# A change to a kernel

A Trainium2 kernel in raw Bass. Each change is traced through the code before it is run; then its result is given, and at the end why.

## The inputs

From the reference program:

~~~python
D_MODEL = 1024
BATCH = 1
SEQ = 512
DEPTH = 2
N_A_LAYERS = DEPTH // 2
N_B_LAYERS = DEPTH - N_A_LAYERS
EPS = 1e-6
GLA_HEADS = 4
GLA_DK = D_MODEL // 2
GLA_DV = D_MODEL
GLA_HK = GLA_DK // GLA_HEADS
GLA_HV = GLA_DV // GLA_HEADS
GLA_GATE_RANK = 16
GLA_GATE_NORM = 16.0
GLA_CHUNK = 64
GLA_IN = 2 * GLA_DK + 2 * GLA_DV + GLA_GATE_RANK
FOX_HD = 64
FOX_HEADS = D_MODEL // FOX_HD
FOX_QBLOCK = 128
FOX_FGATE_BIAS = 2.0
PEER_HEADS = 8
PEER_NKEYS = 128
PEER_EXPERTS = PEER_NKEYS * PEER_NKEYS
PEER_TOPK = 16
PEER_DQ = 256
PEER_TOKBLOCK = 128
kernel_name = "yoco_gla_fox_peer_adaln"
F32 = jnp.float32
_drawn_inputs = setup_inputs
def setup_inputs(seed: int = 0) -> dict:
    key = jax.random.key(seed)
    ks = jax.random.split(key, 21)
    def nrm(k, shape, scale):
        return jax.random.normal(k, shape, F32) * scale
    NA, NB, D = N_A_LAYERS, N_B_LAYERS, D_MODEL
    return {
        'x': nrm(ks[0], (BATCH, SEQ, D), 1.0),
        'c': nrm(ks[1], (BATCH, D), 1.0),
        'mod_w': nrm(ks[2], (DEPTH, D, 6 * D), 0.5 * D ** -0.5),
        'mod_b': nrm(ks[3], (DEPTH, 6 * D), 0.02),
        'gla_w_in': nrm(ks[4], (NA, D, GLA_IN), D ** -0.5),
        'gla_w_gate2': nrm(ks[5], (NA, GLA_GATE_RANK, GLA_DK), GLA_GATE_RANK ** -0.5),
        'gla_b_gate': nrm(ks[6], (NA, GLA_DK), 0.02),
        'gla_o_norm': 1.0 + nrm(ks[7], (NA, GLA_HV), 0.02),
        'gla_w_out': nrm(ks[8], (NA, GLA_DV, D), GLA_DV ** -0.5),
        'kv_mod_w': nrm(ks[9], (D, 2 * D), 0.5 * D ** -0.5),
        'kv_mod_b': nrm(ks[10], (2 * D,), 0.02),
        'fox_w_kvf': nrm(ks[11], (D, 2 * D + FOX_HEADS), D ** -0.5),
        'fox_b_f': FOX_FGATE_BIAS + nrm(ks[12], (FOX_HEADS,), 0.1),
        'fox_k_norm': 1.0 + nrm(ks[13], (FOX_HD,), 0.02),
        'fox_w_qg': nrm(ks[14], (NB, D, 2 * D), D ** -0.5),
        'fox_q_norm': 1.0 + nrm(ks[15], (NB, FOX_HD), 0.02),
        'fox_w_out': nrm(ks[16], (NB, D, D), D ** -0.5),
        'peer_w_q': nrm(ks[17], (DEPTH, D, PEER_HEADS * PEER_DQ), D ** -0.5),
        'peer_sub_keys': nrm(ks[18], (DEPTH, PEER_HEADS, 2, PEER_NKEYS, PEER_DQ // 2), (PEER_DQ // 2) ** -0.5),
        'peer_u': nrm(ks[19], (DEPTH, PEER_EXPERTS, D), D ** -0.5),
        'peer_v': nrm(ks[20], (DEPTH, PEER_EXPERTS, D), PEER_HEADS ** -0.5),
    }
def setup_inputs(seed=0):
    import zlib
    import numpy as np
    out = dict(_drawn_inputs(seed))
    spreads = {}
    factors = {'gla_b_gate': 4.718,
     'gla_o_norm': 3.425,
     'kv_mod_b': 5.52,
     'fox_b_f': 49.448,
     'fox_k_norm': 8.0,
     'fox_q_norm': 8.0}
    for name, (base, spread) in spreads.items():
        noise = np.random.default_rng([zlib.crc32(name.encode()), seed]).standard_normal(out[name].shape)
        drawn = base * np.exp(spread * noise) if base else spread * noise
        out[name] = jnp.asarray(drawn.astype(out[name].dtype))
    for name, factor in factors.items():
        out[name] = (out[name] * factor).astype(out[name].dtype)
    return out
~~~

## The kernel

This version passes the check below. Parts that the changes do not touch are left out, as marked.

~~~python
from contextlib import ExitStack
import concourse.bass as bass
from concourse import mybir
F32 = mybir.dt.float32
U32 = mybir.dt.uint32
U8 = mybir.dt.uint8
ALU = mybir.AluOpType
ACT = mybir.ActivationFunctionType
AX_X = mybir.AxisListType.X
P = 128
D = 1024
SEQ = 512
DC = D // P
HALF = 256
NHALF = SEQ // HALF
TBH = HALF // P
EPS = 1e-6
GLA_H, GLA_HK, GLA_HV, RANK = 4, 128, 256, 16
FOX_H, FOX_HD = 16, 64
# ... lines 20 to 39 left out
COL_ON = COL_BG + GLA_H
COL_KN = COL_ON + 2
COL_QN = COL_KN + 1
COL_BF = COL_QN + 1
NCOL = COL_BF + 1
K_ID, K_ONE, K_BD, K_NEG, K_ZERO, K_IOTA = 0, 128, 256, 384, 512, 640
NCONST = K_IOTA + 16
NSLOT = 8
PAIR = 2
# ... lines 49 to 55 stand in the diff
 negmax_ready p_ready pn_ready pt_ready fo_ready fsig_exp fgated
 act_chain dve_chain out_written""".split()
def build(nc, xt, wt, uv, cols, consts, masks, small, wgate, out):
    ctx = ExitStack()
    with ctx:
        def sb(name, shape, dt=F32):
            return ctx.enter_context(nc.sbuf_tensor(name, shape, dt))
# ... lines 63 to 69 left out
        wg2 = sb("wg2", [RANK, GLA_H * GLA_HK])
# ... lines 71 to 83 left out
        ncum = sb("ncum", [FOX_H, SEQ])
        kvmem = sb("kvmem", [P, 8192])
        tmp = sb("tmp", [P, 9216])
        def view(mem, at, *dims, dt=None):
            n = 1
            for d in dims:
                n *= d
            v = mem[:, at:at + n]
            if dt is not None:
                v = v.bitcast(dt)
            names = "abc"[:len(dims)]
            if len(dims) == 1:
                return v
            return v.rearrange(f"p ({' '.join(names)}) -> p {' '.join(names)}",
                               **{k: d for k, d in zip(names[1:], dims[1:])})
        g_q = view(tmp, 0, GLA_H, HALF)
        g_k = view(tmp, 1024, GLA_H, HALF)
        g_b = view(tmp, 2048, GLA_H * HALF)
        g_d = view(tmp, 3072, GLA_H * HALF)
        g_e = view(tmp, 4096, GLA_H * HALF)
        g_ql = view(tmp, 5120, GLA_H, HALF)
        g_kl = view(tmp, 6144, GLA_H, HALF)
        g_attn = view(tmp, 7168, TBH, GLA_H, P)
        g_kd = view(tmp, 8192, TBH, GLA_H, P)
        g_sq = view(tmp, 3072, DC, HALF)
        g_rs = view(tmp, 5120, GLA_H, HALF)
# ... lines 110 to 115 stand in the diff
        r_q = view(tmp, 0, HP, HALF)
        r_s = view(tmp, 4096, HP, NK)
        r_hot = view(tmp, 4096, NSEL, TOPK)
        r_cand = view(tmp, 6144, PH, TOPK * TOPK)
        r_v = view(tmp, 8192, HP, TOPK)
        r_i = view(tmp, 8448, HP, TOPK, dt=U32)
        r_if = view(tmp, 8704, HP, TOPK)
        r_ts = view(tmp, 8960, PH, TOPK)
        r_tc = view(tmp, 9088, PH, TOPK, dt=U32)
        r_hu = view(tmp, 6144, NSEL, dt=U32)
        r_hf = view(tmp, 6272, NSEL)
        r_sel = view(tmp, 6400, 2, NSEL)
        r_sum = view(tmp, 6656, PH)
        r_max = view(tmp, 6664, PH)
        f_hk = view(tmp, 0, DC, HALF)
        f_o = f_hk
        f_q = view(tmp, 2048, DC, HALF)
# ... lines 133 to 139 stand in the diff
        f_a = tmp[0:FOX_H, 8448:8448 + HALF]
        f_k = view(kvmem, 0, DC, SEQ)
        f_v = view(kvmem, 4096, SEQ // P, D)
        f_nm = sb("f_nm", [P, 2])
        f_sum = sb("f_sum", [P, 2])
        f_inv = sb("f_inv", [P, 2])
        acc = ctx.enter_context(nc.psum_tensor("acc", [P, 2, 512], F32))
        banks = [ctx.enter_context(nc.psum_tensor(f"bank{i}", [P, 512], F32)) for i in range(6)]
        sem = {n: ctx.enter_context(nc.semaphore(n)) for n in SEMS}
# ... lines 149 to 154 left out
        mod_rows = [kvmem[0:MR, 0:256], tmp[0:MR, 8192:8192 + 512], kvmem[0:MR, 0:1024]]
# ... lines 156 to 173 left out
        position = {}
        window = [0, 0]
        def full(eng, name):
            keep_up[eng.engine](position[name])
            b, _, n = fills[name]
            eng.wait_ge(bank_full[b], n)
        def taken(eng, name):
            keep_up[eng.engine](position[name])
            b, n, _ = fills[name]
            eng.wait_ge(bank_taken[b], n)
        keep_up = {}
        def bank_of(name):
            return banks[fills[name][0]]
        def freed(ins, name):
            ins.then_inc(bank_taken[fills[name][0]], 1)
# ... lines 189 to 200 left out
        def _(pe):
# ... lines 202 to 243 left out
            def fill_gap(steps):
                for _ in range(steps):
                    if begun[0] < window[1]:
                        step(begun[0])
            pace = [3.0]
            def bank(name, b):
# ... lines 250 to 253 left out
                position[name] = begun[0]
                return banks[b]
            def done(mm, name):
# ... lines 257 to 259 left out
                position[name] = begun[0]
# ... lines 261 to 283 left out
            def mods(name, b, first, count, at=0):
# ... lines 285 to 288 left out
                with pe.Fori(0, count // MR) as i:
                    for r in range(MR):
# ... lines 291 to 293 left out
                        for c in range(DC):
                            mm = pe.matmul(banks[b][0:MR, bass.ds(i * P + at, P)], cpad[:, c, MR - 1 - r:2 * MR - 1 - r],
# ... lines 296 to 300 left out
                position[name] = begun[0]
            def mod_columns(n, count, parts=("",)):
                for part in parts:
                    taken(pe, f"mod.{n}{part}")
                b = bank(f"modT.{n}", 3)
                for g in range(count // MR):
                    mm = pe.transpose(b[:, g * MR:(g + 1) * MR], mod_rows[n][:, g * P:(g + 1) * P], ident[0:MR, 0:MR])
# ... lines 308 to 314 stand in the diff
                    mm = pe.matmul(b[:, 0:HALF], ones, hT[:, c], start=c == 0, stop=c == DC - 1)
                done(mm, f"ms{n}")
                if key == ("gla", 0, 1):
                    mod_columns(2, 64, ("a", "b"))
                fill_gap(2)
                pe.wait_ge(sem["h_ready"], DC * (n + 1))
            def gla(key):
# ... lines 322 to 331 left out
                taken(pe, f"glow{g}")
# ... lines 333 to 338 left out
                for h in range(1, GLA_H):
                    project(t0 + h, f"q{g}.{h}", hT)
                for h in range(GLA_H):
# ... lines 342 to 344 left out
                for lev in range(8):
                    for w, name, tm in rest[2 * lev:2 * lev + 2]:
                        project(w, name, hT, tm)
                    if lev < 7:
                        pe.wait_ge(sem["ql_ready"], 8 * g + lev + 1)
                        pe.wait_ge(sem["kl_ready"], 8 * g + lev + 1)
                        ql, kl = g_ql, g_kl
                    else:
                        taken(pe, f"k{g}.3")
                        ql, kl = g_q, g_k
                    for tb in range(TBH):
                        ts = slice(tb * P, (tb + 1) * P)
                        b = bank(f"lev{g}.{lev}.{tb}", tb)
                        for h in range(GLA_H):
                            mm = pe.matmul(b[:, h * P:(h + 1) * P], kl[:, h, ts], ql[:, h, ts], start=True, stop=True)
                        done(mm, f"lev{g}.{lev}.{tb}")
                    weave(1.8)
                pe.wait_ge(sem["kl_ready"], 8 * (g + 1))
                for tb in range(TBH):
                    b = bank(f"kd{g}.{tb}", tb)
                    for h in range(GLA_H):
# ... lines 366 to 368 left out
                taken(pe, f"v{g}.7")
                pe.wait_ge(sem["ql_ready"], 8 * (g + 1))
                for tb in range(TBH):
                    block_no = TBH * g + tb
                    ts = slice(tb * P, (tb + 1) * P)
                    if block_no:
                        pe.wait_ge(sem["state_ready"], block_no)
# ... lines 376 to 387 left out
                    if block_no < NHALF * TBH - 1:
                        taken(pe, f"kd{g}.{tb}")
# ... lines 390 to 398 left out
                fill_gap(1)
                pe.wait_ge(sem["sqo_ready"], g + 1)
                for half in range(2):
                    name = f"mso{g}.{half}"
                    b = bank(name, half)
                    for h in (2 * half, 2 * half + 1):
                        for vc in range(2):
                            mm = pe.matmul(b[:, (h % 2) * HALF:(h % 2 + 1) * HALF], ones, g_sq[:, 2 * h + vc],
# ... lines 407 to 411 left out
                fill_gap(3)
                pe.wait_ge(sem["o_ready"], 2 * (g + 1))
                for c in range(DC):
                    project(TILES["gla_out"] + c, f"mix0{g}.{c}", g_o)
            def route(key):
# ... lines 417 to 428 left out
                fill_gap(1)
                taken(pe, f"pq{r}.{HP - 1}")
# ... lines 431 to 443 left out
                if r == 0:
                    open_block()
                    for n in range(64 // MR):
                        mods("mod.2a" if n < 4 else "mod.2b", 4 + n // 4, 48 + MR * n, MR, n % 4 * P)
                        fill_gap(0 if n < 2 else 3)
# ... lines 449 to 456 left out
            def fox(key):
# ... lines 458 to 461 left out
                for c in range(DC):
                    mm = pe.matmul(b[0:FOX_H, 0:HALF], wsmall[:, 1, c], f_hk[:, c], start=c == 0, stop=c == DC - 1)
                done(mm, f"f{hf}")
                def norm(what, i, sq_no):
                    pe.wait_ge(sem["fsq_ready"], 4 * hf + sq_no + 1)
# ... lines 467 to 473 left out
                for c in range(DC):
                    project(TILES["fox_kv"] + c, f"fk{hf}.{c}", f_hk)
                for c in range(DC):
                    project(TILES["fox_kv"] + DC + c, f"fv{hf}.{c}", f_hk, True)
                    if c in (3, 7):
                        norm("k", c // 4, c // 4)
                for c in range(DC):
                    project(TILES["fox_qg"] + c, f"fq{hf}.{c}", hT)
                for c in range(DC):
# ... lines 483 to 488 stand in the diff
                units = [(tb, h) for tb in range(TBH) for h in range(FOX_H)]
                def scores(u):
                    tb, h = units[u]
                    keys = (TBH * hf + tb + 1) * P
                    pb, c, ts = FOX_HD * (h % 2), h // 2, slice(tb * P, (tb + 1) * P)
                    b = bank(f"sc{hf}.{u}", u % 2)
                    pe.matmul(b[:, 0:keys], f_q[pb:pb + FOX_HD, c, ts], f_k[pb:pb + FOX_HD, c, 0:keys],
                              start=True, stop=False)
                    pe.matmul(b[:, 0:keys], ident[0:FOX_H, h:h + 1].to_broadcast([FOX_H, P]), ncum[:, 0:keys],
# ... lines 498 to 507 left out
                def mix(u):
                    tb, h = units[u]
                    taken(pe, f"pt{hf}.{u}")
                    name = f"fo{hf}.{tb}.{h // 8}"
                    b = bank(name, 3) if h % 8 == 0 else banks[3]
# ... lines 513 to 517 left out
                    mm.then_inc(sem["mixed"], 1)
                    position[f"mix{hf}.{u}"] = begun[0]
                scores(0)
                for u in range(len(units) + 1):
# ... lines 522 to 527 left out
                    if u:
                        mix(u - 1)
                    weave(0.9)
                fill_gap(1)
                pe.wait_ge(sem["fgated"], hf + 1)
                for c in range(DC):
                    project(TILES["fox_out"] + c, f"mix1{hf}.{c}", f_o)
# ... lines 535 to 550 left out
        def _(sp):
# ... lines 552 to 555 left out
            sp.dma_start(view(tmp, 7168, 8 * P), masks).then_inc(sem["mask_loaded"], 16)
# ... lines 557 to 584 left out
        def half_of(hf):
            return slice(hf * HALF, (hf + 1) * HALF)
        @block.vector
        def _(dve):
# ... lines 589 to 592 left out
            def settle():
                dve.wait_ge(sem["dve_chain"], chain[0])
            def link(ins):
                mark(ins)
                settle()
            def mod_batch(n, first, count):
                full(dve, f"modT.{n}")
                at = slice(first, first + count)
                link(dve.tensor_tensor(mod[:, at], banks[3][:, 0:count], col[:, COL_MODB + first:COL_MODB + first + count],
                                       ALU.add))
                link(dve.tensor_scalar(mod1[:, at], mod[:, at], 1.0, None, ALU.add))
                dve.sem_inc(bank_taken[3], 1)
                dve.sem_inc(sem["mods_ready"], 1)
            def adaln(key):
# ... lines 607 to 609 left out
                freed(dve.tensor_scalar(rms[:], bank_of(f"ms{n}")[:, 0:HALF], 1.0 / D, EPS, ALU.mult, ALU.add), f"ms{n}")
                taken(dve, f"ms{n}")
                dve.sem_inc(sem["ms_ready"], 1)
                dve.wait_ge(sem["rms_ready"], n + 1)
                link(dve.reciprocal(rms[:], rms[:]))
                dve.tensor_tensor(hT[:], xT[:, :, half_of(hf)],
                                  rms[:].rearrange("p (o t) -> p o t", o=1).to_broadcast([P, DC, HALF]),
                                  ALU.mult).then_inc(sem["xn_ready"], 1)
            def add_residual(l, hf, names, gate_at, signal):
                for c in range(DC):
                    full(dve, names[c])
                    x = xT[:, c, half_of(hf)]
                    freed(dve.scalar_tensor_tensor(x, bank_of(names[c])[:, 0:HALF], mod[:, gate_at + c:gate_at + c + 1],
                                                   x, ALU.mult, ALU.add), names[c])
                dve.drain().then_inc(signal, DC)
            dotted, weighed, added, here, credit = [0], [0], [0], [0], [0.0]
# ... lines 626 to 629 left out
            def dot(r, q, tb):
                u = ring[:, r, 0:D]
                dve.tensor_tensor_reduce(u, u, htok[:, q % 2, tb], 1.0, 0.0, ALU.mult, ALU.add,
                                         dots[:, r:r + 1]).then_inc(sem["dot_ready"], 1)
            def weigh(r, gate_of):
                dve.tensor_scalar(diag[:, r], ident, acts[:, r:r + 1], gate_of, ALU.mult, ALU.mult)\
                   .then_inc(sem["diag_ready"], 1)
            def add_block(b):
# ... lines 638 to 640 left out
                for c in range(DC):
                    at = hf * HALF + tb * P
                    x = xT[:, c, at:at + P]
                    ins = dve.scalar_tensor_tensor(x, acc[:, c // 4, (c % 4) * P:(c % 4 + 1) * P],
                                                   mod[:, 48 * l + 40 + c:48 * l + 41 + c], x, ALU.mult, ALU.add)
# ... lines 646 to 649 left out
                dve.sem_inc(x_ffn[l][hf], 1)
                if tb == TBH - 1:
                    dve.sem_inc(sem["dots_done"], 1)
            def catch_up(x):
                for at in range(here[0], min(x, window[1]) + 1):
                    here[0] = at
                    keep_step(at)
# ... lines 657 to 680 left out
            def work(us):
                credit[0] += us
                while credit[0] >= 2.6:
                    credit[0] -= 2.6
                    catch_up(here[0] + 1)
            def told(name, n):
                position[name, n] = here[0]
            keep_up[dve.engine] = catch_up
            open_window(None)
            def log_sigmoid_first(z, a, signal):
                dve.scalar_tensor_tensor(a, z, -1.0, z, ALU.mult, ALU.min).then_inc(signal, 1)
            def log_sigmoid_last(z, a):
                link(dve.scalar_tensor_tensor(z, z, 0.0, a, ALU.min, ALU.subtract))
            def gla(key):
                g = key[2]
                adaln(key)
                if g == 0:
                    dve.wait_ge(sem["mask_loaded"], 16)
                    link(dve.tensor_copy(levmask[:], view(tmp, 7168, 8, P)))
                else:
                    mod_batch(2, 48, 64)
                link(dve.memset(g_attn, 0.0))
                d3 = g_d.rearrange("p (a b) -> p a b", a=GLA_H)
                for i in range(2):
# ... lines 705 to 707 left out
                    for h in (2 * i, 2 * i + 1):
                        ins = dve.tensor_scalar(d3[:, h], b[:, (h % 2) * HALF:(h % 2 + 1) * HALF],
                                                col[:, COL_BG + h:COL_BG + h + 1], None, ALU.add)
                    freed(ins, name)
                    taken(dve, name)
# ... lines 713 to 715 left out
                for i in range(GLA_H * TBH):
                    ts = slice(i * P, (i + 1) * P)
                    mark(dve.tensor_tensor_scan(g_b[:, ts], ones, g_d[:, ts], 0.0, ALU.mult, ALU.add))
                settle()
                def keep(lev):
                    for tb in range(TBH):
                        name = f"lev{g}.{lev}.{tb}"
                        full(dve, name)
# ... lines 724 to 729 stand in the diff
                    dv = g_d.rearrange("p (n t) -> p n t", n=nb)
                    link(dve.tensor_tensor(dv, bv, bv[:, :, half - 1:half].to_broadcast([P, nb, 2 * half]), ALU.subtract))
                    if lev:
                        dve.wait_ge(sem["kl_ready"], 8 * g + lev)
                    dve.scalar_tensor_tensor(g_e, g_d, -1.0, g_d, ALU.mult, ALU.min).then_inc(sem["level_gap"], 1)
                    if lev:
                        keep(lev - 1)
                    if lev == 0:
                        taken(dve, f"k{g}.3")
# ... lines 739 to 753 stand in the diff
                dve.tensor_tensor(g_ql, g_q, d3, ALU.mult).then_inc(sem["ql_ready"], 1)
                settle()
                for tb in range(TBH):
                    block_no = TBH * g + tb
                    if block_no == NHALF * TBH - 1:
                        break
                    for half in range(2):
                        name = f"st{g}.{tb}.{half}"
                        full(dve, name)
                        for h in (2 * half, 2 * half + 1):
# ... lines 764 to 766 left out
                            else:
                                ins = dve.scalar_tensor_tensor(g_state[:, h], g_state[:, h],
                                                               g_el[:, h * TBH + tb:h * TBH + tb + 1], new,
                                                               ALU.mult, ALU.add)
                        freed(ins, name)
                    taken(dve, f"st{g}.{tb}.1")
                    dve.sem_inc(sem["state_ready"], 1)
                for half in range(2):
                    name = f"mso{g}.{half}"
                    full(dve, name)
# ... lines 777 to 792 stand in the diff
                if g == 0:
                    mod_batch(1, 16, 32)
                add_residual(0, g, [f"mix0{g}.{c}" for c in range(DC)], 16, x_mix[0][g])
            def top16(values, indices, src):
                n = src.shape[1]
                us = 0.06 + src.shape[2] / 960.0
                for i in range(n):
                    mark(dve.max(values[:, i, 0:8], src[:, i]))
                    work(us)
                settle()
                for i in range(n):
                    mark(dve.max_index(indices[:, i, 0:8], values[:, i, 0:8], src[:, i]))
                    work(us)
                for i in range(n):
                    mark(dve.match_replace(src[:, i], values[:, i, 0:8], src[:, i], NEG))
                    work(us)
                settle()
                for i in range(n):
                    mark(dve.max(values[:, i, 8:16], src[:, i]))
                    work(us)
                settle()
                for i in range(n):
                    mark(dve.max_index(indices[:, i, 8:16], values[:, i, 8:16], src[:, i]))
                    work(us)
                settle()
            def route(key):
# ... lines 819 to 821 left out
                for tb in range(TBH):
                    taken(dve, f"s{r}.{tb}.3")
# ... lines 824 to 826 left out
                    link(dve.tensor_tensor(r_cand.rearrange("p h (a b) -> p h a b", a=TOPK),
                                           halves[:, :, 0].unsqueeze(3).to_broadcast([P, PH, TOPK, TOPK]),
                                           halves[:, :, 1].unsqueeze(2).to_broadcast([P, PH, TOPK, TOPK]), ALU.add))
                    top16(r_ts, r_tc, r_cand)
                    mark(dve.tensor_copy(r_max.unsqueeze(2), r_ts[:, :, 0:1]))
                    settle()
# ... lines 833 to 835 left out
                    for side in range(2):
                        tc = r_tc.rearrange("p a b -> p (a b)")
                        if side == 0:
                            link(dve.tensor_scalar(r_hu, tc, 4, None, ALU.logical_shift_right))
                        else:
                            link(dve.tensor_scalar(r_hu, tc, TOPK - 1, None, ALU.bitwise_and))
                        link(dve.tensor_copy(r_hf, r_hu))
                        link(dve.tensor_tensor(r_hot, r_hf.unsqueeze(2).to_broadcast([P, NSEL, TOPK]),
# ... lines 844 to 846 left out
                        link(dve.tensor_tensor(hot, hot, names.unsqueeze(2).to_broadcast([P, PH, TOPK, TOPK]), ALU.mult))
                        work(5.0)
                        mark(dve.tensor_reduce(r_sel[:, side], r_hot, AX_X, ALU.add))
                        work(2.3)
                    settle()
                    if r >= 2:
                        dve.wait_ge(sem["acc_full"], 2 * TBH * (r - 1))
                    mine = slice(tb * NSEL, (tb + 1) * NSEL)
                    link(dve.scalar_tensor_tensor(r_hf, r_sel[:, 0], float(NK), r_sel[:, 1], ALU.mult, ALU.add))
                    mark(dve.tensor_scalar(idx[:, r % 2, mine], r_hf, float(l * EXPERTS), None, ALU.add))
                    dve.wait_ge(sem["top_exp"], TBH * r + tb + 1)
                    link(dve.tensor_reduce(r_sum, r_ts, AX_X, ALU.add))
                    link(dve.reciprocal(r_sum, r_sum))
                    dve.tensor_tensor(gate[:, r % 2, mine].rearrange("p (h k) -> p h k", h=PH), r_ts,
                                      r_sum.unsqueeze(2).to_broadcast([P, PH, TOPK]), ALU.mult)\
# ... lines 862 to 879 left out
            def fox(key):
                hf = key[2]
                if hf == 0:
                    link(dve.tensor_scalar(qn8[:], col[:, COL_QN:COL_QN + 1], FOX_HD ** -0.5, None, ALU.mult))
# ... lines 884 to 886 left out
                freed(dve.tensor_scalar(f_z, bank_of(name)[0:FOX_H, 0:HALF], col[0:FOX_H, COL_BF:COL_BF + 1], None,
                                        ALU.add), name)
                taken(dve, name)
                log_sigmoid_first(f_z, f_a, sem["fgate_abs"])
                dve.wait_ge(sem["fgate_soft"], hf + 1)
                link(dve.scalar_tensor_tensor(f_z, f_z, 0.0, f_a, ALU.min, ALU.subtract))
                at = hf * HALF
                one_row = ones[0:FOX_H, 0:1].to_broadcast([FOX_H, HALF])
                dve.tensor_tensor_scan(ncum[:, at:at + HALF], one_row, f_z,
                                       ncum[:, at - 1:at] if hf else 0.0, ALU.mult, ALU.subtract)\
                   .then_inc(sem["cum_ready"], 1)
                def norm(x, what, i, sq_no, gain):
                    if 4 * hf + sq_no:
                        dve.wait_ge(sem["fn_ready"], 4 * hf + sq_no)
                    for half in range(2):
                        name = f"fms{hf}.{what}{i}.{half}"
                        full(dve, name)
# ... lines 904 to 909 stand in the diff
                for i in range(2):
                    norm(f_k[:, 4 * i:4 * i + 4, half_of(hf)], "k", i, i, col[:, COL_KN:COL_KN + 1])
                for i in range(2):
                    norm(f_q[:, 4 * i:4 * i + 4], "q", i, 2 + i, qn8[:, 0:1])
                nu = TBH * FOX_H
                def negmax(u):
                    keys = (TBH * hf + u // FOX_H + 1) * P
                    name = f"sc{hf}.{u}"
# ... lines 918 to 924 stand in the diff
                        negmax(u + 1)
                    dve.wait_ge(sem["p_ready"], nu * hf + u + 1)
                    at = slice(u % 2, u % 2 + 1)
                    freed(dve.reciprocal(f_inv[:, at], f_sum[:, at]), f"sc{hf}.{u}")
# ... lines 929 to 939 stand in the diff
            dve.tensor_copy(cpad[:, :, MR - 1:MR], col[:, COL_C:COL_C + DC].unsqueeze(2)).then_inc(sem["cpad_ready"], 1)
            dve.wait_ge(sem["const_loaded"], 16)
            mod_batch(0, 0, 16)
            for q, stages in PLAN:
                open_window(q)
                if q is not None and not stages:
                    gather(q)
                for key in stages:
                    {"gla": gla, "route": route, "fox": fox}[key[0]](key)
                    if key[0] == "route":
                        catch_up(end_of_window(q))
        @block.scalar
        def _(act):
            chain = [0]
            def link(ins):
                chain[0] += 1
                ins.then_inc(sem["act_chain"], 1)
                act.wait_ge(sem["act_chain"], chain[0])
            activated, summed, here = [0], [0], [0]
            def take_sums(b):
                act.wait_ge(sem["acc_full"], 2 * b + 1)
                act.activation(htok[:, b // TBH % 2, b % TBH], acc[:].rearrange("p a b -> p (a b)"), ACT.Copy)\
                   .then_inc(sem["otok_ready"], 1)
            def catch_up(x):
                for at in range(here[0], min(x, window[1]) + 1):
                    here[0] = at
                    keep_step(at)
            def keep_step(x):
                while activated[0] < min(x + 1, window[1]):
                    s = activated[0]
                    activated[0] += 1
                    at = slice(PAIR * s % NSLOT, PAIR * s % NSLOT + PAIR)
# ... lines 972 to 976 left out
            keep_up[act.engine] = catch_up
            open_window(None)
            def x_is_ready(key):
# ... lines 980 to 984 left out
                else:
                    catch_up(position[f"mix{l}{hf}.{DC - 1}"])
                    act.wait_ge(x_mix[l][hf], DC)
            def adaln(key):
# ... lines 989 to 991 left out
                if n:
                    prev = [k for k in LN if LN[k] == n - 1][0]
                    full(act, {"gla": f"v{prev[2]}.{DC - 1}", "route": f"pq{RT.get(prev[1:])}.{HP - 1}",
                               "fox": f"fg{prev[2]}.{DC - 1}"}[prev[0]])
                act.activation(hT[:], xT[:, :, half_of(hf)], ACT.Square).then_inc(sem["sq_ready"], 1)
                catch_up(position[f"ms{n}"])
# ... lines 998 to 1001 left out
                if kind == "fox":
                    for c in range(DC):
                        act.activation(f_hk[:, c], hT[:, c], ACT.Identity, bias=mod[:, 96 + c:97 + c],
                                       scale=mod1[:, 104 + c:105 + c]).then_inc(sem["hk_ready"], 1)
                base = 48 * l + (24 if kind == "route" else 0)
                for c in range(DC):
                    act.activation(hT[:, c], hT[:, c], ACT.Identity, bias=mod[:, base + c:base + c + 1],
                                   scale=mod1[:, base + 8 + c:base + 9 + c]).then_inc(sem["h_ready"], 1)
            def take(name, dst, scale=1.0, src=None):
                full(act, name)
                b = bank_of(name)[:]
                freed(act.activation(dst, src(b) if src else b, ACT.Copy, scale=scale), name)
            def take_mods(name, rows, tiles):
                catch_up(position[name])
                act.wait_ge(sem["mod_tiles"], tiles)
                freed(act.activation(rows, bank_of(name)[0:MR, 0:rows.shape[1]], ACT.Copy), name)
            def left(b):
# ... lines 1019 to 1021 left out
            def four(b):
                return b.rearrange("p (a b) -> p a b", a=4)
            def gla(key):
                g = key[2]
                adaln(key)
                take(f"glow{g}", g_low, src=lambda b: b[0:RANK, 0:HALF])
                take(f"q{g}.0", g_q[:, 0], GLA_HK ** -0.5, left)
                catch_up(position[f"gate{g}.1"])
                act.wait_ge(sem["gate_abs"], g + 1)
                link(act.activation(g_e, g_e, ACT.Exp))
                act.activation(g_e, g_e, ACT.Ln, bias=1.0).then_inc(sem["gate_soft"], 1)
                for h in range(1, GLA_H):
                    take(f"q{g}.{h}", g_q[:, h], GLA_HK ** -0.5, left)
                for h in range(GLA_H):
                    take(f"k{g}.{h}", g_k[:, h], 1.0, left)
                for lev in range(8):
                    if lev < 7:
                        act.wait_ge(sem["level_gap"], 7 * g + lev + 1)
                        act.activation(g_e, g_e, ACT.Exp, scale=1.0 / 16).then_inc(sem["level_exp"], 1)
                    for i in (2 * lev, 2 * lev + 1):
                        if i < DC:
                            take(f"g{g}.{i}", g_g[:, i], 1.0, left)
# ... lines 1044 to 1049 stand in the diff
                for tb in range(TBH):
                    take(f"kd{g}.{tb}", g_kd[:, tb], 1.0, four)
                for tb in range(TBH):
                    for half in range(2):
                        take(f"o{g}.{tb}.{half}", g_o[:, 4 * half:4 * half + 4, tb * P:(tb + 1) * P], 1.0, four)
                taken(act, f"o{g}.{TBH - 1}.1")
                act.wait_ge(sem["ql_ready"], 8 * (g + 1))
                act.wait_ge(sem["kl_ready"], 8 * (g + 1))
                act.activation(g_sq, g_o, ACT.Square).then_inc(sem["sqo_ready"], 1)
# ... lines 1059 to 1065 stand in the diff
                r = RT[key[1:]]
                adaln(key)
                if r >= 2:
                    act.wait_ge(sem["dots_done"], r - 1)
                for b4 in range(4):
                    tb, half = b4 // 2, b4 % 2
                    take(f"htok{r}.{b4}", htok[:, r % 2, tb, half * 512:(half + 1) * 512])
                for j in range(HP):
                    take(f"pq{r}.{j}", r_q[:, j], 1.0, left)
                for tb in range(TBH):
                    n = TBH * r + tb
                    if tb:
                        catch_up(position["s_free", n])
# ... lines 1079 to 1081 left out
                    for b4 in range(4):
                        take(f"s{r}.{tb}.{b4}", r_s[:, 4 * b4:4 * b4 + 4], 1.0, four)
                    catch_up(position["top_ready", n + 1])
                    act.wait_ge(sem["top_ready"], n + 1)
                    act.activation(r_ts, r_ts, ACT.Exp).then_inc(sem["top_exp"], 1)
# ... lines 1087 to 1089 left out
            def gather(q):
                for b in range(TBH * q, TBH * q + TBH):
                    with act.Fori(0, NSEL // NSLOT) as i:
                        for pr in range(NSLOT // PAIR):
                            at = slice(PAIR * pr, PAIR * pr + PAIR)
# ... lines 1095 to 1097 left out
            def fox(key):
                hf = key[2]
                adaln(key)
                catch_up(position[f"f{hf}"])
                act.wait_ge(sem["fgate_abs"], hf + 1)
                link(act.activation(f_a, f_a, ACT.Exp))
                act.activation(f_a, f_a, ACT.Ln, bias=1.0).then_inc(sem["fgate_soft"], 1)
                def square(x, after):
                    taken(act, after)
                    act.activation(f_sq, x, ACT.Square).then_inc(sem["fsq_ready"], 1)
                def root(sq_no):
                    catch_up(position[f"fms{hf}.{'kkqq'[sq_no]}{sq_no % 2}.1"])
                    act.wait_ge(sem["fms_ready"], 4 * hf + sq_no + 1)
# ... lines 1111 to 1128 stand in the diff
                    catch_up(position[f"sc{hf}.{u}"])
                    act.wait_ge(sem["negmax_ready"], nu * hf + u + 1)
                    if u >= 2:
                        full(act, f"pt{hf}.{u - 2}")
                    act.activation(f_p[:, u % 2, 0:keys], bank_of(f"sc{hf}.{u}")[:, 0:keys], ACT.Exp,
                                   bias=f_nm[:, u % 2:u % 2 + 1], accum_out=f_sum[:, u % 2:u % 2 + 1])\
                       .then_inc(sem["p_ready"], 1)
                probs(0)
                for u in range(nu):
                    keys = (TBH * hf + u // FOX_H + 1) * P
                    if u + 1 < nu:
                        probs(u + 1)
                    if u >= 2:
# ... lines 1142 to 1158 stand in the diff
                if q is not None and not stages:
                    gather(q)
                for key in stages:
                    {"gla": gla, "route": route, "fox": fox}[key[0]](key)
                    if key[0] == "route":
                        catch_up(end_of_window(q))
        @block.gpsimd
        def _(pool):
            fetched = [0]
            def catch_up(x):
                while fetched[0] < min(x + 4, window[1]):
                    s = fetched[0]
                    fetched[0] += 1
                    b = s // BLOCK_STEPS
                    if s % BLOCK_STEPS == 0:
                        pool.wait_ge(sem["route_ready"], b + 1)
                    at = PAIR * s - b * NSEL + b % TBH * NSEL
                    r = PAIR * s % NSLOT
                    pool.wait_ge(sem["slots_used"], PAIR * s + PAIR)
                    for i in range(PAIR):
                        pool.indirect_dma_start(ring[:, r + i], None, uv,
                                                bass.IndirectOffsetOnAxis(ap=idx[:, b // TBH % 2, at + i:at + i + 1], axis=0))\
                            .then_inc(row_ready[r + i], 16)
            keep_up[pool.engine] = catch_up
            open_window(None)
            def gla(key):
                g = key[2]
                taken(pool, f"k{g}.3")
                e3 = g_e.rearrange("p (a b) -> p a b", a=GLA_H)
                for lev in range(8):
                    if lev:
                        i = 2 * lev - 1 if lev < 7 else 15
                        catch_up(position[f"g{g}.{i}" if i < DC else f"v{g}.{i - DC}"])
                    if lev < 7:
                        pool.wait_ge(sem["level_exp"], 7 * g + lev + 1)
                    else:
                        pool.wait_ge(sem["last_exp"], g + 1)
                    if lev:
                        full(pool, f"lev{g}.{lev - 1}.{TBH - 1}")
                    pool.tensor_tensor(g_kl, g_k, e3, ALU.mult).then_inc(sem["kl_ready"], 1)
# ... lines 1199 to 1215 left out
            for q, stages in PLAN:
# ... lines 1217 to 1219 left out
                for key in stages:
                    if key[0] == "gla":
                        gla(key)
                    if key[0] == "route":
                        catch_up(end_of_window(q))
def layout(inputs):
# ... lines 1226 to 1253 left out
    col[:, COL_BG:COL_BG + GLA_H] = column(a["gla_b_gate"][0])
    col[:, COL_ON:COL_ON + 2] = column(a["gla_o_norm"][0])
    for half in range(2):
        col[half * FOX_HD:(half + 1) * FOX_HD, COL_KN] = a["fox_k_norm"]
        col[half * FOX_HD:(half + 1) * FOX_HD, COL_QN] = a["fox_q_norm"][0]
    col[:FOX_H, COL_BF] = a["fox_b_f"]
    wsmall = np.stack([small(gla_in[:, wide:]), small(kvf[:, 2 * D:])], axis=1).reshape(P, -1)
    const = np.zeros((P, NCONST), np.float32)
    at = np.arange(P)
# ... lines 1263 to 1268 left out
    for lev, half in enumerate(LEVELS + [0]):
        m = row == colm if not half else ((row // (2 * half) == colm // (2 * half))
                                          & (row % (2 * half) < half) & (colm % (2 * half) >= half))
        mask[:, lev] = m
# ... lines 1273 to 1275 left out
GLA_IN_WIDE = 2 * GLA_H * GLA_HK + 2 * GLA_H * GLA_HV
# ... lines 1277 to 1288 left out
~~~

## The check

Each version is built for the chip and then run in the instruction-level simulator with its race detector on. The run must end, and the outputs must be finite and agree with the reference within bounds. A version can fail by a data race, a semaphore race, a deadlock, NaN or inf, wrong values, a read of memory that it has not written, or a refusal by the build. The simulator fills memory that was never written with NaN and refuses most reads of bytes that still belong to an earlier tile.

## Change 1, to the kernel above

~~~diff
--- before.py
+++ after.py
@@ -49,7 +49,7 @@
 SEMS = """x_loaded mask_loaded mixed const_loaded col_loaded small_loaded tile_started cpad_ready mod_tiles mods_ready
  sq_ready ms_ready rms_ready xn_ready h_ready hk_ready glow_ready gate_abs gate_soft qk_ready
  g_ready v_ready level_gap level_exp ql_ready kl_ready attn_ready last_gap last_exp chunk_exp
- kd_ready ot_ready state_ready sqo_ready mso_ready rmso_ready silu_exp o_ready
+ kd_ready ot_ready state_ready sqo_ready mso_ready rmso_ready silu_exp silu_done o_ready
  htok_ready qp_ready s_ready s_free top_ready top_exp route_ready
  slots_used dot_ready gelu_ready diag_ready idx_staged acc_full otok_ready acc_free dots_done
  fgate_abs fgate_soft cum_ready fk_raw fq_raw fg_raw fv_ready fsq_ready fms_ready frms_ready fn_ready
@@ -110,6 +110,7 @@
         g_low = kvmem[0:RANK, 7168:7168 + HALF]
         g_el = view(kvmem, 7168 + HALF, GLA_H * TBH)
         g_g = view(kvmem, 0, DC, HALF)
+        g_sig = view(kvmem, 7440, 2, HALF)
         g_v = view(kvmem, 2048, TBH, D)
         g_o = view(kvmem, 4096, DC, HALF)
         g_state = view(kvmem, 6144, GLA_H, GLA_HV)
@@ -133,7 +134,6 @@
         f_g = view(tmp, 4096, DC, HALF)
         f_p = view(tmp, 6144, 2, SEQ)
         f_pt = view(tmp, 7168, 2, SEQ)
-        f_e = view(tmp, 6144, DC, HALF)
         f_sq = view(tmp, 6144, 4, HALF)
         f_rs = view(tmp, 7168, 4, HALF)
         f_z = tmp[0:FOX_H, 8192:8192 + HALF]
@@ -308,7 +308,7 @@
                 done(mm, f"modT.{n}")
             def adaln(key):
                 n = LN[key]
-                fill_gap(1)
+                fill_gap(2)
                 pe.wait_ge(sem["sq_ready"], n + 1)
                 b = bank(f"ms{n}", 0)
                 for c in range(DC):
@@ -483,6 +483,7 @@
                     project(TILES["fox_qg"] + DC + c, f"fg{hf}.{c}", hT)
                     if c in (3, 7):
                         norm("q", c // 4, 2 + c // 4)
+                fill_gap(2)
                 pe.wait_ge(sem["fn_ready"], 4 * (hf + 1))
                 pe.wait_ge(sem["cum_ready"], hf + 1)
                 taken(pe, f"fv{hf}.{DC - 1}")
@@ -724,6 +725,12 @@
                         m = levmask[:, lev].rearrange("p (o b) -> p o b", o=1).to_broadcast([P, GLA_H, P])
                         freed(dve.copy_predicated(g_attn[:, tb], m, bank_of(name)[:].rearrange("p (a b) -> p a b", a=GLA_H)),
                               name)
+                def silu(pair):
+                    dve.wait_ge(sem["silu_exp"], 4 * g + pair + 1)
+                    two = g_g[:, 2 * pair:2 * pair + 2]
+                    link(dve.tensor_scalar(g_sig, g_sig, 1.0, None, ALU.add))
+                    link(dve.reciprocal(g_sig, g_sig))
+                    dve.tensor_tensor(two, two, g_sig, ALU.mult).then_inc(sem["silu_done"], 1)
                 for lev, half in enumerate(LEVELS):
                     nb = GLA_H * HALF // (2 * half)
                     bv = g_b.rearrange("p (n t) -> p n t", n=nb)
@@ -739,15 +746,19 @@
                     dve.wait_ge(sem["level_exp"], 7 * g + lev + 1)
                     dve.tensor_tensor(g_ql, g_q, g_e.rearrange("p (a b) -> p a b", a=GLA_H), ALU.mult)\
                        .then_inc(sem["ql_ready"], 1)
+                    if lev >= 5:
+                        silu(lev - 5)
                 bv = g_b.rearrange("p (n t) -> p n t", n=GLA_H * TBH)
                 dve.wait_ge(sem["kl_ready"], 8 * g + 7)
                 dve.wait_ge(sem["ql_ready"], 8 * g + 7)
                 dve.tensor_tensor(g_e.rearrange("p (n t) -> p n t", n=GLA_H * TBH),
                                   bv[:, :, P - 1:P].to_broadcast([P, GLA_H * TBH, P]), bv, ALU.subtract)\
                    .then_inc(sem["last_gap"], 1)
+                silu(2)
                 keep(6)
                 keep(7)
                 dve.drain().then_inc(sem["attn_ready"], 1)
+                silu(3)
                 dve.wait_ge(sem["chunk_exp"], g + 1)
                 mark(dve.tensor_copy(g_el.rearrange("p (n o) -> p n o", o=1),
                                      g_d.rearrange("p (n t) -> p n t", n=GLA_H * TBH)[:, :, P - 1:P]))
@@ -777,16 +788,15 @@
                     freed(dve.tensor_scalar(g_rs[:, 2 * half:2 * half + 2], bank_of(name)[:].rearrange("p (a b) -> p a b", a=2),
                                             1.0 / GLA_HV, EPS, ALU.mult, ALU.add), name)
                 dve.drain().then_inc(sem["mso_ready"], 1)
+                catch_up(here[0] + 1)
                 dve.wait_ge(sem["rmso_ready"], g + 1)
                 link(dve.reciprocal(g_rs, g_rs))
                 ov = g_o.rearrange("p (h v) t -> p h v t", h=GLA_H)
-                sv = g_sq.rearrange("p (h v) t -> p h v t", h=GLA_H)
+                sv = g_g.rearrange("p (h v) t -> p h v t", h=GLA_H)
                 for vc in range(2):
                     mark(dve.tensor_tensor(ov[:, :, vc], ov[:, :, vc], g_rs, ALU.mult))
-                dve.wait_ge(sem["silu_exp"], g + 1)
-                link(dve.tensor_scalar(g_sq, g_sq, 1.0, None, ALU.add))
-                link(dve.reciprocal(g_sq, g_sq))
-                link(dve.tensor_tensor(g_sq, g_sq, g_g, ALU.mult))
+                settle()
+                dve.wait_ge(sem["silu_done"], 4 * (g + 1))
                 for vc in range(2):
                     dve.scalar_tensor_tensor(ov[:, :, vc], ov[:, :, vc], col[:, COL_ON + vc:COL_ON + vc + 1],
                                              sv[:, :, vc], ALU.mult, ALU.mult).then_inc(sem["o_ready"], 1)
@@ -904,6 +914,9 @@
                         freed(dve.tensor_scalar(f_rs[:, 2 * half:2 * half + 2], bank_of(name)[:].rearrange("p (a b) -> p a b", a=2),
                                                 1.0 / FOX_HD, EPS, ALU.mult, ALU.add), name)
                     dve.drain().then_inc(sem["fms_ready"], 1)
+                    catch_up(position[(f"fv{hf}.5", f"fq{hf}.1", f"fg{hf}.5", f"fg{hf}.7")[sq_no]])
+                    if sq_no == 3:
+                        catch_up(here[0] + 1)
                     dve.wait_ge(sem["frms_ready"], 4 * hf + sq_no + 1)
                     link(dve.reciprocal(f_rs, f_rs))
                     dve.scalar_tensor_tensor(x, x, gain, f_rs, ALU.mult, ALU.mult).then_inc(sem["fn_ready"], 1)
@@ -918,7 +931,15 @@
                     full(dve, name)
                     dve.tensor_reduce(f_nm[:, u % 2:u % 2 + 1], bank_of(name)[:, 0:keys], AX_X, ALU.max, negate=True)\
                        .then_inc(sem["negmax_ready"], 1)
+                def heads(u):
+                    tb, half = u // FOX_H, u % FOX_H // 8
+                    name = f"fo{hf}.{tb}.{half}"
+                    catch_up(position[f"mix{hf}.{u}"])
+                    dve.wait_ge(sem["mixed"], nu * hf + u + 1)
+                    at = (slice(None), slice(4 * half, 4 * half + 4), slice(tb * P, (tb + 1) * P))
+                    freed(dve.tensor_tensor(f_o[at], banks[3][:].rearrange("p (a b) -> p a b", a=4), f_g[at], ALU.mult), name)
                 negmax(0)
+                dve.wait_ge(sem["fsig_exp"], hf + 1)
                 for u in range(nu):
                     keys = (TBH * hf + u // FOX_H + 1) * P
                     if u + 1 < nu:
@@ -929,11 +950,14 @@
                     taken(dve, f"sc{hf}.{u}")
                     p = f_p[:, u % 2, 0:keys]
                     dve.tensor_scalar(p, p, f_inv[:, at], None, ALU.mult).then_inc(sem["pn_ready"], 1)
-                catch_up(position[f"mix{hf}.{nu - 1}"])
-                dve.wait_ge(sem["fsig_exp"], hf + 1)
-                link(dve.tensor_scalar(f_e, f_e, 1.0, None, ALU.add))
-                link(dve.reciprocal(f_e, f_e))
-                dve.tensor_tensor(f_o, f_o, f_e, ALU.mult).then_inc(sem["fgated"], 1)
+                    if u < DC:
+                        link(dve.tensor_scalar(f_g[:, u], f_g[:, u], 1.0, None, ALU.add))
+                        link(dve.reciprocal(f_g[:, u], f_g[:, u]))
+                    if u > 2 and (u - 2) % 8 == 7:
+                        heads(u - 2)
+                heads(nu - 1)
+                taken(dve, f"fo{hf}.{TBH - 1}.1")
+                dve.sem_inc(sem["fgated"], 1)
                 add_residual(1, hf, [f"mix1{hf}.{c}" for c in range(DC)], 64, x_mix[1][hf])
             dve.wait_ge(sem["col_loaded"], 16)
             link(dve.memset(cpad[:], 0.0))
@@ -1044,6 +1068,13 @@
                         else:
                             c = i - DC
                             take(f"v{g}.{c}", g_v[:, :, c * P:(c + 1) * P], 1.0, left2)
+                    if lev >= 4:
+                        pair = 4 * g + lev - 4
+                        taken(act, f"g{g}.{2 * (lev - 4) + 1}")
+                        if pair:
+                            act.wait_ge(sem["silu_done"], pair)
+                        act.activation(g_sig, g_g[:, 2 * (lev - 4):2 * (lev - 4) + 2], ACT.Exp, scale=-1.0)\
+                           .then_inc(sem["silu_exp"], 1)
                 act.wait_ge(sem["last_gap"], g + 1)
                 act.activation(g_e, g_e, ACT.Exp, scale=1.0 / 16).then_inc(sem["last_exp"], 1)
                 act.activation(g_d, g_b, ACT.Exp, scale=1.0 / 16).then_inc(sem["chunk_exp"], 1)
@@ -1059,7 +1090,6 @@
                 catch_up(position[f"mso{g}.1"])
                 act.wait_ge(sem["mso_ready"], g + 1)
                 act.activation(g_rs, g_rs, ACT.Sqrt).then_inc(sem["rmso_ready"], 1)
-                act.activation(g_sq, g_g, ACT.Exp, scale=-1.0).then_inc(sem["silu_exp"], 1)
                 if g == 0:
                     take_mods("mod.1", mod_rows[1], 48)
             def route(key):
@@ -1111,18 +1141,31 @@
                     act.activation(f_rs, f_rs, ACT.Sqrt).then_inc(sem["frms_ready"], 1)
                 for c in range(DC):
                     take(f"fk{hf}.{c}", f_k[:, c, half_of(hf)], 1.0, left)
-                for i in range(2):
-                    square(f_k[:, 4 * i:4 * i + 4, half_of(hf)], f"fk{hf}.{DC - 1}")
-                    for c in range(4 * i, 4 * i + 4):
+                def values(cs):
+                    for c in cs:
                         take(f"fv{hf}.{c}", f_v[:, TBH * hf:TBH * hf + TBH, c * P:(c + 1) * P], 1.0, left2)
-                    root(i)
-                for c in range(DC):
-                    take(f"fq{hf}.{c}", f_q[:, c], 1.0, left)
-                for i in range(2):
-                    square(f_q[:, 4 * i:4 * i + 4], f"fq{hf}.{DC - 1}")
-                    for c in range(4 * i, 4 * i + 4):
+                def queries(cs):
+                    for c in cs:
+                        take(f"fq{hf}.{c}", f_q[:, c], 1.0, left)
+                def gates(cs):
+                    for c in cs:
                         take(f"fg{hf}.{c}", f_g[:, c], 1.0, left)
-                    root(2 + i)
+                square(f_k[:, 0:4, half_of(hf)], f"fk{hf}.{DC - 1}")
+                values(range(0, 6))
+                root(0)
+                square(f_k[:, 4:8, half_of(hf)], f"fk{hf}.{DC - 1}")
+                values(range(6, 8))
+                queries(range(0, 2))
+                root(1)
+                queries(range(2, 8))
+                square(f_q[:, 0:4], f"fq{hf}.{DC - 1}")
+                gates(range(0, 6))
+                root(2)
+                square(f_q[:, 4:8], f"fq{hf}.{DC - 1}")
+                gates(range(6, 8))
+                root(3)
+                taken(act, f"fg{hf}.{DC - 1}")
+                act.activation(f_g, f_g, ACT.Exp, scale=-1.0).then_inc(sem["fsig_exp"], 1)
                 nu = TBH * FOX_H
                 def probs(u):
                     keys = (TBH * hf + u // FOX_H + 1) * P
@@ -1142,17 +1185,6 @@
                         catch_up(position[f"pt{hf}.{u}"])
                         act.wait_ge(sem["mixed"], nu * hf + u - 1)
                     take(f"pt{hf}.{u}", f_pt[:, u % 2, 0:keys], 1.0, lambda b: b[:, 0:keys])
-                    if u and (u - 1) % 8 == 7:
-                        heads(hf, u - 1)
-                heads(hf, nu - 1)
-                act.wait_ge(sem["mixed"], nu * (hf + 1))
-                act.activation(f_e, f_g, ACT.Exp, scale=-1.0).then_inc(sem["fsig_exp"], 1)
-            def heads(hf, u):
-                tb, half = u // FOX_H, u % FOX_H // 8
-                catch_up(position[f"mix{hf}.{u}"])
-                act.wait_ge(sem["mixed"], TBH * FOX_H * hf + u + 1)
-                freed(act.activation(f_o[:, 4 * half:4 * half + 4, tb * P:(tb + 1) * P], four(banks[3][:]), ACT.Copy),
-                      f"fo{hf}.{tb}.{half}")
             take_mods("mod.0", mod_rows[0], 16)
             for q, stages in PLAN:
                 open_window(q)
~~~

### Trace

1. The hunks in order.
- SEMS gains `silu_done`.
- `g_sig` is added at kvmem 7440, two rows of 256. `f_e` (tmp 6144..8192) is removed.
- PE `adaln` uses `fill_gap(2)` instead of 1. PE `fox` gets `fill_gap(2)` before the `fn_ready` wait.
- DVE `gla` gets `silu(pair)`, called after levels 5 and 6, after `last_gap` and after `attn_ready`. The tail loses its silu on `g_sq` and reads `g_g`. A `catch_up(here[0] + 1)` is added.
- DVE fox `norm` catches up before `frms_ready`. `heads` moves from ACT to DVE, reading `banks[3]` and `f_g` and writing `f_o`. The sigmoid is finished in `f_g` for u < 8.
- ACT `gla` writes `g_sig` at levels 4..7 and loses the late Exp. ACT fox reorders its takes, exponentiates `f_g` early, and loses `heads` and the final `mixed` wait.

2. Does `g_sig` overlap anything live? `g_state` is 6144..7168, `g_low` 7168..7424 and `g_el` 7424..7432. `g_sig` covers 7440..7952 of 8192. `g_o` ends at 6144. `mod_rows` use kvmem only up to 1024. `f_v` covers this range, but is written in fox, after both gla stages. No printed view collides.

3. Silu handshake, g=0. ACT level 4 takes v.0 and v.1, waits `taken(act, "g0.1")`, skips the `silu_done` wait (pair 0), and raises `silu_exp` to 1. ACT level 5 needs `level_gap` 6, which DVE posts before `silu(0)`. ACT posts `level_exp` 6, takes v.2 and v.3, then waits `silu_done` 1. DVE at level 5 passes `level_exp` 6, waits `silu_exp` 1 (already posted) and posts `silu_done` 1. Level 6 is the same with 2.
- At level 7 ACT waits `silu_done` 3 before its last Exp. DVE posts `last_gap`, then runs `silu(2)`, which waits `silu_exp` 3, posted at level 6. What precedes it on DVE is `kl_ready` 7 and `ql_ready` 7; Pool's level 6 needs `level_exp` 7, also posted by ACT before that wait. ACT posts `silu_exp` 4 and goes on to `last_gap`. `keep(7)` needs PE level 7, whose projections v.6 and v.7 ACT took before the wait. `silu(3)` waits 4. No cycle.
- g=1 starts at pair = 4: ACT waits `silu_done` 4, DVE waits `silu_exp` 5. The counts agree.

4. Are the bytes ordered? Pair k reads g_g rows 2k and 2k+1, and `taken` names g.1, g.3, g.5, g.7 at levels 4..7. ACT is a strict FIFO, and this wait is on a completion increment of the later take, so row 2k has landed too. DVE's two `link` calls close the read-after-write on `g_sig`, which the Trainium skill's Vector engine page says program order does not. The multiply overwrites `two` only after `silu_exp`, hence after ACT read it. The next ACT write to `g_sig` waits `silu_done`. Each semaphore has one producer.

5. Is the tail value right? Old: g_g / (1 + exp(-g_g)) in `g_sq`. New: the same in `g_g`, and `sv` has the same (h, v) layout. `settle()` covers the `ov` marks, and `silu_done` 4(g+1) covers all four pairs. `g_rs` is still linked. `g_g` is now read as late as the `o_ready` instructions, so a later ACT write must follow them. The mod.2 take into kvmem[0:1024] sits in route 0, and `x_is_ready` has ACT wait `x_mix[0][0]`, raised after a `dve.drain()`. That closes it as far as printed; PLAN itself is left out.

6. Could `catch_up(here[0] + 1)` in gla hang? DVE stands at p, the position of mso.1. PE issues `fill_gap(3)` before waiting `o_ready`, so steps p..p+2 do not need DVE's later output, except their own diagonals. ACT has only `mso_ready` in front of it, raised by the drain before the catch-up, and afterwards catches up to the mix position. The body of DVE `keep_step` is left out. In the printed uses, `full` at position p runs it before waiting on work that follows steps below p; one more step is then covered by PE's `fill_gap(3)`. No cycle appears.

7. Fox norms. sq_no 0: DVE raises `fms_ready` first, then catches up to fv.5. ACT takes fv.0..5 before `root(0)`, and PE between norm k0 (after fv.3) and fv.5 needs ACT's takes. sq_no 1: norm k1 follows fv.7; ACT takes fv.6, fv.7, fq.0, fq.1, then `root(1)`; DVE goes to fq.1. sq_no 2: norm q0 follows fg.3, its square is issued before `gates(range(0, 6))`, and DVE goes to fg.5. sq_no 3: fg.7 is already past, then one more step, while PE has `fill_gap(2)`. If PE's second gap step lacks its diagonal, DVE still posts `fn_ready` and supplies it at `full` of sc.0. This closes.
- `f_sq` reuse: each new square follows a `root`, whose `fms_ready` wait means PE finished reading the old one. `f_rs` reuse is held by DVE's `fn_ready` wait.

8. Early sigmoid. ACT waits `taken(act, fg.7)`, then Exp in place over `f_g`, tmp 4096..6144, apart from `f_p` and `f_pt`. DVE waits `fsig_exp` after `negmax(0)`; ACT posts it before `probs(0)`, so the order is consistent. At u = 0..7 row u gets two linked operations. The first `heads` is at u=9, so all eight rows are ready. The value is 1/(1+exp(-x)), as before.

9. `heads` on DVE. It is called at u = 9, 17, 25 for units 7, 15, 23, and after the loop for 31: four calls, one per fo name. PE's `mix(u - 1)` puts mix(7) in trip 8. DVE at u=9 first posts `pn_ready` 10, then waits `mixed` 8. PE's mix(8) in trip 9 needs bank 3 freed by that call; its transpose of unit 9 needs `pn_ready` 10, posted already. DVE's next negmax needs sc.11, which PE makes in a later trip, after the free. ACT's trip 9 waits `mixed` 8 and its trip 10 waits 9, both reachable.

10. Legality and memory: `banks[3]` viewed [P,4,128], `f_g[at]` and `f_o[at]` both [P,4,128]. One PSUM input, fp32, output in SBUF. PE cannot write bank 3 during the read, since `bank` for the next name needs the free. `f_o` shares tmp 0..2048 with `f_hk`, whose PE readers precede the mix that DVE has waited for. `f_q` at 2048..4096 is untouched.

11. Removed waits. ACT's last `mixed` wait guarded `f_e` over `f_p`/`f_pt`, and `f_e` is gone. ACT's next use of tmp is behind `x_mix` for that half, assuming its route follows, and `x_mix` comes after PE read `f_o`. Before `fgated`, `taken(dve, fo.1.1)` waits on a completion increment, so the bare `sem_inc` is not early.

12. PE `adaln` with two steps: ACT's Square does not wait on PE's new step, and both helpers catch up to the position of `ms`, which moved with the gap. Pool is free to fetch there. This closes, subject to the unprinted step bodies.

13. Weighing: no printed line yields a fault. The riskiest new access is DVE's read of `banks[3]` in `heads`, closed by `dve.wait_ge(sem["mixed"], nu * hf + u + 1)` and by the `freed` that gates PE's next fill. The residual risk is a hang in the left-out `keep_step`. The version is expected to pass.

Verdict before the run: it passes the check (chance of passing: 86 in 100).

### Result

The version deadlocked.

~~~text
DeadlockException: Deadlock detected!
simulate(): machine quiescent with 52 timeline(s) still parked — deadlock:
  core 0 I-13955: parked on SemWait { wait: SyncWait { sync_type: semaphore, id: 147, ant_name: Some("dot_ready"), wait_mode: sem_ge_imm, wait_value: Some(104), wait_reg: None }, receive_overhead_ns: 8 }
  core 0 I-15971: parked on SemWait { wait: SyncWait { sync_type: semaphore, id: 146, ant_name: Some("slots_used"), wait_mode: sem_ge_imm, wait_value: Some(110), wait_reg: None }, receive_overhead_ns: 8 }
  core 0 I-18549: parked on SemWait { wait: SyncWait { sync_type: semaphore, id: 106, ant_name: Some("tile_started"), wait_mode: sem_ge_reg, wait_value: None, wait_reg: Some("SP_tmp_7952") }, receive_overhead_ns: 0 }
  core 0 I-2532: parked on SemWait { wait: SyncWait { sync_type: semaphore, id: 149, ant_name: Some("diag_ready"), wait_mode: sem_ge_imm, wait_value: Some(101), wait_reg: None }, receive_overhead_ns: 29 }
[cut]
~~~

## Trying a fix

The message, cut after four timelines, parks waits on dot_ready 104, slots_used 110, diag_ready 101 and tile_started; likely ACT, Pool, PE and SP, with DVE in the cut part. Rows go in pairs, so PE likely lacks step 50's diagonal and ACT step 51's dots, both DVE work. The added silu(2) waits for silu_exp 4 * g + 3. In ACT's level 6 that follows the takes of v.4 and v.5, whose full first catches up to their positions. DVE's last keep, keep(5), reached only level 5; the steps woven just before v.5 lack DVE, which is held in silu(2). Step 3 overlooked this. A repair can advance DVE past v.5 first. keep(6) does so, since PE projects v.4 and v.5 before level 6. The other silu calls already follow such a keep.

~~~diff
--- before.py
+++ after.py
@@ -755,6 +755,6 @@
                                   bv[:, :, P - 1:P].to_broadcast([P, GLA_H * TBH, P]), bv, ALU.subtract)\
                    .then_inc(sem["last_gap"], 1)
+                keep(6)
                 silu(2)
-                keep(6)
                 keep(7)
                 dve.drain().then_inc(sem["attn_ready"], 1)
~~~

keep(6) needs only ql_ready and kl_ready 8 * g + 7, already posted, and ACT's takes through v.5, which need silu_done 4 * g + 1 at most. DVE then posts silu_done 4 * g + 3 before keep(7), so ACT's level 7 proceeds. Counts and memory stay the same. The remaining risk is a second hang in fox or at the added catch_up(here[0] + 1), which the first one hid; their printed positions match ACT's order, but the step bodies are left out. Chance of passing: 85 in 100.

The patched version passed the check.

The pass confirms that the printed order of `silu(2)` and `keep(6)` held the fault, and that no second one was hidden in this check; the patched version was not run on a chip. The `slots_used` wait matches Pool's printed `pool.wait_ge(sem["slots_used"], PAIR * s + PAIR)` with s = 54. Which engines the other three parked waits belong to stays a guess at left-out lines, and DVE's own wait is not in the printed part of the message. The patch cures the hang and keeps the change, giving up only the place of `silu(2)` ahead of level 6's banks. A `catch_up` to v.5's position before `silu(2)` might serve too, untested.

## Why change 1 failed

The rule comes from the code: while background steps are interleaved, DVE must have caught up to the fills that ACT takes first before it waits on ACT. Before the change, DVE's `level_exp` wait stood behind `taken(dve, f"k{g}.3")` at level 0 and behind `keep(lev - 1)` at every later level, and `keep(6)` and `keep(7)` stood ahead of `chunk_exp`.

A chip would hang too, because these are real semaphore waits and neither DVE nor ACT, whose queues are strict FIFO, can pass one; the Trainium skill's hang page lists unsatisfiable waits as a cause.

The trace in hindsight. Step 3 went wrong. It said that `silu(2)` "waits `silu_exp` 3, posted at level 6" and closed with "No cycle". For g=1 it checked only that the counts agree. It followed the named semaphores and omitted the `keep_up` call inside every `full`. At g=0 the first stage likely runs before any routing, so the omission costs nothing there; at g=1 gather steps are likely interleaved, though PLAN is left out.

The printed `full`, `take`, DVE `catch_up` and PE `weave(1.8)` were enough to show that nothing had brought DVE up to v.5's position before `silu(2)`. That steps really fall in this gap at g=1 rests on left-out lines, and the two runs bear it out. Step 6 tested one added `catch_up` for a hang, but nothing asked which new wait lacked one. Step 13 put the risk in the `banks[3]` read and in `keep_step`, and its claim that no printed line yields a fault is false.

To carry over. When a new cross-engine wait goes into a kernel whose engines also emit interleaved background work, find the position the awaited engine must reach first. Then check that the waiting engine has already emitted its share up to that position, for every stage that has an open window.
